# A change to a kernel

A Trainium2 kernel in raw Bass. Each change is traced through the code before it is run; then its result is given, and at the end why.

## The inputs

From the reference program:

~~~python
D_MODEL = 2048
BATCH = 1
SEQ = 256
DEPTH = 2
DEC_BATCH = 8
DEC_SEQ = 4
PAST_LEN = 1024
PAGE_SIZE = 128
D_A = D_MODEL // 2
A_GROUPS = 8
A_CHUNK = 128
B_HEADS = 8
B_HEAD_DIM = (D_MODEL // 2) // B_HEADS
D_B = B_HEADS * B_HEAD_DIM
MOBA_BLOCK = 256
MOBA_TOPK = 3
Q_BLOCK = 128
D_C = D_MODEL
CONV_W = 31
N_AB = (DEPTH + 1) // 2
N_CONV = DEPTH // 2
EPS = 1e-6
NEG = -1e30
kernel_name = 'hybrid_chunkmlp_moba_conformer_decode_step'
_drawn_inputs = setup_inputs
def setup_inputs(seed: int = 0) -> dict:
    key = jax.random.key(seed)
    ks = jax.random.split(key, 32)
    f = jnp.float32
    n_pages = PAST_LEN // PAGE_SIZE
    n_phys = (DEC_BATCH * n_pages * 5) // 4
    nrm = lambda k, s, sc: jax.random.normal(k, s, f) * sc
    d_ab_in = 3 * D_A + 4 * D_B
    perm = jax.random.permutation(ks[5], n_phys)[:DEC_BATCH * n_pages]
    return {
        'x_prompt': nrm(ks[0], (BATCH, SEQ, D_MODEL), 1.0),
        'x_sample': nrm(ks[1], (DEC_BATCH, DEC_SEQ, D_MODEL), 1.0),
        'cache_b_k': nrm(ks[2], (N_AB, n_phys, PAGE_SIZE, B_HEADS, B_HEAD_DIM), 1.0),
        'cache_b_v': nrm(ks[3], (N_AB, n_phys, PAGE_SIZE, B_HEADS, B_HEAD_DIM), 1.0),
        'state_c_conv': nrm(ks[4], (N_CONV, DEC_BATCH, CONV_W - 1, D_C), 0.5),
        'page_table': perm.reshape(DEC_BATCH, n_pages).astype(jnp.int32),
        'c_prompt': nrm(ks[6], (BATCH, D_MODEL), 1.0),
        'c_sample': nrm(ks[7], (DEC_BATCH, D_MODEL), 1.0),
        'ada_w': nrm(ks[8], (DEPTH, D_MODEL, 3 * D_MODEL), 0.5 * D_MODEL ** -0.5),
        'ada_b': nrm(ks[9], (DEPTH, 3 * D_MODEL), 0.01),
        'norm_g': 1.0 + nrm(ks[10], (DEPTH, D_MODEL), 0.05),
        'ab_w_in': nrm(ks[11], (N_AB, D_MODEL, d_ab_in), D_MODEL ** -0.5),
        'a_ln_g': 1.0 + nrm(ks[12], (N_AB, D_A), 0.05),
        'a_ln_b': nrm(ks[13], (N_AB, D_A), 0.05),
        'a_ws': nrm(ks[14], (N_AB, A_GROUPS, A_CHUNK, A_CHUNK), A_CHUNK ** -0.5),
        'a_bs': 1.0 + nrm(ks[15], (N_AB, A_GROUPS, A_CHUNK), 0.1),
        'ab_w_out': nrm(ks[16], (N_AB, D_A + D_B, D_MODEL), (D_A + D_B) ** -0.5),
        'c_w_in': nrm(ks[17], (N_CONV, D_MODEL, 3 * D_C), D_MODEL ** -0.5),
        'c_conv_w': nrm(ks[18], (N_CONV, CONV_W, D_C), CONV_W ** -0.5),
        'c_conv_b': nrm(ks[19], (N_CONV, D_C), 0.01),
        'c_ln_g': 1.0 + nrm(ks[20], (N_CONV, D_C), 0.05),
        'c_ln_b': nrm(ks[21], (N_CONV, D_C), 0.05),
        'c_w_out': nrm(ks[22], (N_CONV, D_C, D_MODEL), D_C ** -0.5),
        'final_norm_g': 1.0 + nrm(ks[23], (D_MODEL,), 0.05),
    }
def setup_inputs(seed=0):
    import zlib
    import numpy as np
    out = dict(_drawn_inputs(seed))
    spreads = {}
    factors = {'ada_b': 3.653, 'a_bs': 5.728, 'c_conv_b': 8.0, 'c_ln_g': 8.0, 'c_ln_b': 8.0}
    for name, (base, spread) in spreads.items():
        noise = np.random.default_rng([zlib.crc32(name.encode()), seed]).standard_normal(out[name].shape)
        drawn = base * np.exp(spread * noise) if base else spread * noise
        out[name] = __import__('jax').numpy.asarray(drawn.astype(out[name].dtype))
    for name, factor in factors.items():
        out[name] = (out[name] * factor).astype(out[name].dtype)
    return out
~~~

## The kernel

This version passes the check below. Parts that the changes do not touch are left out, as marked.

~~~python
from contextlib import ExitStack
import concourse.bass as bass
from concourse import mybir
F32 = mybir.dt.float32
F32R = mybir.dt.float32r
I32 = mybir.dt.int32
ACT = mybir.ActivationFunctionType
ALU = mybir.AluOpType
AX = mybir.AxisListType
P = 128
D = 2048
KC = D // P
SEQ = 256
NS, DS = 8, 4
SR0 = SEQ
R = SEQ + NS * DS
HEADS, HD = 8, 128
# ... lines 18 to 23 left out
CW = 31
HALO = CW - 1
NC9 = 1 + NS
EPS = 1e-6
NEG = -1e30
QSCALE = HD ** -0.5
SLOPES = [2.0 ** (-8.0 * (h + 1) / HEADS) for h in range(HEADS)]
PAIRS_QKV, PAIRS_REST, PAIRS_OUT, PAIRS_AB, PAIRS_Z = 12, 16, 8, 16, 8
P_AB = PAIRS_QKV + PAIRS_REST + PAIRS_OUT
# ... lines 33 to 39 stand in the diff
def trunk(nc, x_prompt, x_sample, cache_k, cache_v, state_conv, page_table, c_prompt, c_sample, ada_w, ada_b,
          norm_g, ab_w_in, a_ln_g, a_ln_b, a_ws, a_bs, ab_w_out, c_w_in, c_conv_w, c_conv_b, c_ln_g, c_ln_b,
          c_w_out, final_norm_g, y_prompt, y_sample, k_prompt, v_prompt, k_sample, v_sample, a_v_sample,
          conv_prompt, conv_sample):
    ada_v = ada_w.rearrange("l (k p) n -> l p k n", p=P)
    win_v = ab_w_in[0].rearrange("(k p) n -> p k n", p=P)
# ... lines 46 to 50 left out
    xp_v = x_prompt[0]
    xs_v = x_sample.rearrange("s i d -> (s i) d")
# ... lines 53 to 59 left out
    with ExitStack() as ctx:
        def sb(name, shape, dt=F32):
            return ctx.enter_context(nc.sbuf_tensor(name, shape, dt))
        def sem(name):
            return ctx.enter_context(nc.semaphore(name))
        XT = sb("XT", [P, KC, R])
        HH = sb("HH", [P, KC, R], F32R)
        HL = sb("HL", [P, KC, R], F32R)
        NACT = 56 * R
        ACTS = sb("ACTS", [P, NACT])
        WRAW = sb("WRAW", [P, 4, 4, 256])
        WHI = sb("WHI", [P, 4, 4, 256], F32R)
        WLO = sb("WLO", [P, 4, 4, 256], F32R)
        XR = sb("XR", [P, 4, 2048])
        CT = sb("CT", [P, KC, 32])
        ADA = sb("ADA", [P, 48, NC9])
        VT = sb("VT", [P, 208])
        IDENT = sb("IDENT", [P, P])
        ONES = sb("ONES", [P, P])
        SCR = sb("SCR", [P, 3 * R])
        CWT = sb("CWT", [P, KC, CW])
        RT = sb("RT", [P, 4])
        PS = ctx.enter_context(nc.psum_tensor("PS", [P, 8, 512], F32))
        ACC = [0, 1, 2, 3]
# ... lines 84 to 90 stand in the diff
        V_ALNG, V_ALNB = VT[:, 32:40], VT[:, 40:48]
        V_CB, V_CLNG, V_CLNB = VT[:, 48:64], VT[:, 64:80], VT[:, 80:96]
        V_FIN = VT[:, 96:112]
        V_ADAB = VT[:, 112:208]
        def A(lo, n, parts=P):
            return ACTS[0:parts, lo:lo + n]
        def chunks(first, n):
            return A(first * R, n * R).rearrange("p (c r) -> p c r", r=R)
        Q, K, V = chunks(0, 8), chunks(8, 8), chunks(16, 8)
        U, VA = chunks(32, 8), chunks(40, 8)
        KSM = A(15744, 160)
# ... lines 102 to 106 left out
        QROW, SLROW, SLOFF = KSM[:, 90:91], KSM[:, 91:92], KSM[:, 92:96]
        OMASK = KSM[:, 96:160].rearrange("p (b n) -> p b n", b=2)
# ... lines 109 to 117 stand in the diff
        ROWSEED = A(13824, P)
# ... lines 119 to 142 left out
        GP = SEQ + HALO + NS * EXPOS
        GLU = A(0, KC * GP).rearrange("p (c n) -> p c n", n=GP)
        Y = HF
        STROW = [GLU[0:120, :, HALO + P * t:HALO + P * t + P] for t in range(2)]
        EX = A(HOFF + KC * R, EXPOS * TAPROWS).rearrange("p (o l) -> p o l", l=TAPROWS)
# ... lines 148 to 154 stand in the diff
        s_setup_pe = sem("setup_transposed")
        s_setup_cp = sem("setup_copied")
        s_silu, s_crow = sem("cond_silu"), sem("cond_loaded")
# ... lines 158 to 164 left out
            "final_by_dve", "y_stored"))
# ... lines 166 to 175 stand in the diff
        s_act, s_dve, s_pool = sem("act_chain"), sem("dve_chain"), sem("pool_chain")
        s_stat, s_root = sem("statistic_ready"), sem("root_ready")
        s_rowt, s_rowc, s_rowc2 = sem("kv_rows_turned"), sem("kv_rows_copied"), sem("kv_rows_out")
        s_qs = sem("q_scaled")
# ... lines 180 to 203 left out
        xt_tr, xt_cp, acc_part = sem("x_turned"), sem("x_copied"), sem("partial_sums_taken")
        x_sq, x_diag, x_rb, s_sc = sem("x_row_squares"), sem("x_factors_spread"), sem("x_factors_summed"), sem("scale_ready")
        s_cw, s_cwt = sem("conv_weights_loaded"), sem("conv_weights_turned")
        s_xn = sem("x_times_factor")
# ... lines 208 to 215 left out
        def link(eng, who, ins):
            chain_n[who] += 1
            ins.then_inc(chain_sem[who], 1)
            eng.wait_ge(chain_sem[who], chain_n[who])
        def bc(ap, shape):
            return ap.to_broadcast(shape)
        def part(ap):
            return ap.rearrange("p c (s i) -> p c s i", i=DS)
        def store(eng, dst, src):
# ... lines 225 to 232 stand in the diff
                return win_v, 4 * (i % 4), 256 * col
# ... lines 234 to 243 stand in the diff
                act.wait_ge(w_used, i - 3)
            act.activation(WHI[:, i % 4], WRAW[:, i % 4], ACT.Copy).then_inc(w_hi, 1)
        def lo(eng, i):
            c = i % 4
            eng.wait_ge(w_hi, i + 1)
            eng.tensor_tensor(WLO[:, c], WRAW[:, c], WHI[:, c].bitcast(F32), ALU.subtract).then_inc(w_lo[c], 1)
        def product(pe, i, kk, n, k, banks, start, stop, read=None):
            c, out = i % 4, PS[:, banks[n], 0:R]
            whi, wlo = WHI[:, c, kk, n * P:(n + 1) * P], WLO[:, c, kk, n * P:(n + 1) * P]
            first = pe.matmul(out, whi, HH[:, k, :], start=start, stop=False)
            if read is not None:
                first.then_inc(read, 1)
            pe.matmul(out, whi, HL[:, k, :], start=False, stop=False)
            return pe.matmul(out, wlo, HH[:, k, :], start=False, stop=stop)
# ... lines 258 to 264 stand in the diff
                pe.wait_ge(w_lo[i % 4], i // 4 + 1)
            last = product(pe, i, kk, g % 2, 4 * c + kk, bank_pair(job), c == 0 and kk == 0, c == 3 and kk == 3, read)
            if g == 7:
                last.then_inc(w_used, 1)
        def rest_chunk(pe, n):
            for g in range(8):
                rest_part(pe, n, g)
# ... lines 272 to 278 stand in the diff
                pe.wait_ge(s_hl, KC + k + 1)
                for n in range(2):
                    last = product(pe, i, kk, n, k, bank_pair(q), h == 0 and kk == 0, h == 1 and kk == 3)
            last.then_inc(w_used, 1)
            if block is not None:
                ada_sum(pe, 16 + block, block, M1)
        def load_pair(sp, p, w_v, col):
            for c in range(4):
                sp.wait_ge(w_lo[c], p)
                sp.dma_start(WRAW[:, c], w_v[:, 4 * c:4 * c + 4, col:col + 256]).then_inc(w_raw[c], 16)
# ... lines 289 to 294 left out
        def products(pe, p, parity, inputs, turn=None):
            pe.wait_ge(acc_free, JO + p - 1)
            for c in range(4):
# ... lines 298 to 303 left out
                last.then_inc(w_used, 1)
                if c == 1 and turn is not None:
                    final_turn(pe, turn)
        def need(x, c):
            return 32 * min(x, 16) + 64 * max(0, min(x, 32) - 16) + 32 * max(0, x - 32)
# ... lines 309 to 315 stand in the diff
                             ada_v[layer, :, k:k + 2, col:col + 512]).then_inc(x_rdy[c], 16)
        def load_ada4(sp, x, a):
            for c in range(4):
                load_ada(sp, x, a, c)
        def ada_quarter(pe, x, a, bank, c):
            if a and c == 0:
                pe.wait_ge(ada_done, a)
            pe.wait_ge(x_rdy[c], need(x + 1, c))
            for kk in range(4):
                src = XR[:, c, kk * 512:(kk + 1) * 512].rearrange("p (m j b) -> p j m b", m=4, j=4)
                for j in range(4):
                    dst = PS[32 * j:32 * j + 32, bank, 0:P].rearrange("p (m b) -> p m b", m=4)
                    last = pe.matmul(dst, CT[:, 4 * c + kk, :], src[:, j],
                                     start=c == 0 and kk == 0, stop=c == 3 and kk == 3)
            last.then_inc(x_used[c], 1)
        def ada_sum(pe, x, a, bank, between=None):
            for c in range(4):
                ada_quarter(pe, x, a, bank, c)
# ... lines 334 to 376 stand in the diff
            link(dve, "dve", dve.tensor_tensor(sc, sc, bc(V_NORM[:, 16 * layer:16 * layer + 16].unsqueeze(2), [P, 16, NC9]), ALU.mult))
        def add_gated(dve, used, parity, n, seq):
            dve.wait_ge(w_used, used)
# ... lines 380 to 390 left out
            dve.tensor_tensor(xs, acc, xs, ALU.add).then_inc(s_res, 1)
            dve.wait_ge(s_res, seq + 1)
            dve.sem_inc(acc_free, 1)
        def root(act, n):
            act.wait_ge(s_stat, n)
            act.activation(RB, RB, ACT.Sqrt).then_inc(s_root, 1)
        def lo_part(dve, src, k, dst, count):
# ... lines 398 to 409 stand in the diff
                            (a_ln_b.rearrange("l (k p) -> (l k) p", p=P), 8),
                            (c_conv_b.rearrange("l (k p) -> (l k) p", p=P), 16),
# ... lines 412 to 441 stand in the diff
                pe.wait_ge(xt_cp, k - 3)
            for t, rows in ((0, P), (1, P), (2, NS * DS)):
# ... lines 444 to 522 stand in the diff
                link(dve, "dve", dve.tensor_scalar(OTMP[:, b, :], IOTA4, QROW, None, ALU.is_le))
            link(dve, "dve", dve.tensor_tensor(OTMP, OTMP, OMASK, ALU.mult))
            link(dve, "dve", dve.tensor_scalar(OTMP, OTMP, -NEG, NEG, ALU.mult, ALU.add))
            for n in range(NBLK):
                dve.tensor_scalar(SLOFF[:, n:n + 1], SLROW, float(BLOCK * n), None, ALU.mult)
# ... lines 528 to 551 stand in the diff
            pool.affine_select(out=IDENT[:], in_=IDENT[:], compare_op=ALU.not_equal, fill=1.0, base=0,
                               pattern=[[-1, P]], channel_multiplier=1).then_inc(s_ident, 1)
            pool.memset(ONES[:], 1.0).then_inc(s_ident, 1)
            pool.memset(RT[:, 3:4], EPS)
            pool.memset(RT[:, 0:3], 1.0).then_inc(s_ident, 1)
# ... lines 557 to 569 left out
                    last = pool.memset(OMASK[32 * j:32 * j + 32, b, DS * s:DS * s + DS], 1.0)
# ... lines 571 to 576 stand in the diff
                                         allow_small_or_imprecise_dtypes=True))
            pool.affine_select(out=PMASK[:, 0:P], in_=PMASK[:, 0:P], compare_op=ALU.is_ge, fill=-1e33, base=0,
                               pattern=[[-1, P]], channel_multiplier=1)
# ... lines 580 to 653 stand in the diff
# ... lines 654 to 656 left out
        def row_fill(pe, f):
            t, rt, half = FILLS[f]
            rows = P if rt < 2 else NS * DS
# ... lines 660 to 715 left out
        def prompt_out(pe, g):
# ... lines 717 to 724 left out
            pe.matmul(PS[:, M3, P:2 * P], v0, pt[:, P:2 * P], start=True, stop=False)
# ... lines 726 to 740 stand in the diff
            pe.wait_ge(ada_done, 12)
# ... lines 742 to 801 left out
        def prompt_take(dve, g):
            dve.wait_ge(s_po, g + 1)
            dve.tensor_copy(Q[:, g, 0:SEQ], PS[:, M3, 0:SEQ]).then_inc(s_pf, 1)
        def prompt_dve(dve):
            row_copy(dve, 7).then_inc(s_rowc2, 1)
# ... lines 807 to 816 stand in the diff
# ... lines 817 to 899 left out
        def k_pe(pe):
# ... lines 901 to 930 left out
# ... lines 931 to 937 stand in the diff
            act.wait_ge(zt_rdy, x + 1)
            act.sem_inc(acc_free, 1)
# ... lines 940 to 960 left out
        def row_exp(act, b):
            act.wait_ge(s_max, b + 1)
            act.activation(SROW, SROW, ACT.Exp, bias=NMAX, accum_out=ZSUM).then_inc(s_exp, 1)
        def k_act(act):
            act.wait_ge(s_kv, 16 * 5)
            act.wait_ge(s_po, HEADS)
            for u in range(8):
                for c in range(4):
                    k_save(act, u, c, 0)
                    if c % 2 == 0:
                        hi(act, 67 + 2 * u + c // 2)
# ... lines 972 to 978 stand in the diff
# ... lines 979 to 1163 left out
                    last.then_inc(g_vt, 1)
# ... lines 1165 to 1171 stand in the diff
            act.wait_ge(w_used, 109 + k // 4)
            act.wait_ge(zt_use, 5 + k // 2)
            act.activation(HH[:, k, :], VA[:, k, :], ACT.Copy).then_inc(s_hh, 1)
# ... lines 1175 to 1212 left out
        def mix_samples(dve):
# ... lines 1214 to 1216 left out
            for s in range(DS):
# ... lines 1218 to 1222 left out
                if s:
                    link(dve, "dve", dve.tensor_tensor(MIXS[:, :, :, s:], MIXS[:, :, :, s:], MIXT[:, :, :, s:], ALU.add))
# ... lines 1225 to 1231 stand in the diff
            va = VA[:, 2 * x:2 * x + 2, :]
# ... lines 1233 to 1433 left out
        def norm1_act(act):
# ... lines 1435 to 1446 left out
            act.wait_ge(w_used, 4 * P_AB)
            for k in range(KC):
                if k == 2:
                    state_copy(act, 5)
                if k == 4:
                    hi(act, 4 * P_AB + 2)
                    state_copy(act, 6)
                    state_copy(act, 7)
                if k == 8:
                    hi(act, 4 * P_AB + 3)
                act.wait_ge(s_hf, 4 + (k + 1 if k < 4 else k // 4 + 4))
                act.activation(HH[:, k, :], HF[:, k, :], ACT.Identity, bias=ADA[:, k, 0:1]).then_inc(s_hh, 1)
        def norm1_dve(dve):
            rb = PS[:, M2, 0:R]
            dve.wait_ge(s_root, 3)
            dve.reciprocal(rb, RB).then_inc(s_stat, 1)
            dve.wait_ge(s_stat, 3)
            def samples(q):
                hs = HF[:, 4 * q:4 * q + 4, SR0:R]
# ... lines 1466 to 1792 left out
        def out1_dve(dve):
# ... lines 1794 to 1817 left out
            dst, src, rows, rt = row_view(9)
            dve.tensor_scalar(dst, src, RT[:, 0:1], None, ALU.mult).then_inc(f_end0, 1)
            dve.tensor_scalar(YROW[2][:, 0:1536], YROW[2][:, 0:1536], RT[0:NS * DS, 2:3], None, ALU.mult)
            dst, src, rows, rt = row_view(11)
            dve.tensor_scalar(dst, src, RT[0:rows, 2:3], None, ALU.mult).then_inc(f_end0, 1)
        def out1_pool(pool):
# ... lines 1824 to 1827 left out
            for s in range(NS):
# ... lines 1829 to 1844 stand in the diff
# ... lines 1845 to 1976 left out
~~~

## The check

Each version is built for the chip and then run in the instruction-level simulator with its race detector on. The run must end, and the outputs must be finite and agree with the reference within bounds. A version can fail by a data race, a semaphore race, a deadlock, NaN or inf, wrong values, a read of memory that it has not written, or a refusal by the build. The simulator fills memory that was never written with NaN and refuses most reads of bytes that still belong to an earlier tile. The race detector takes semaphore waits and drains, with what follows from them, as order. Queue order serves between TensorE's matmuls and transposes, except in the row-tile case below; on another engine it does not order a compute instruction's write after an earlier compute instruction's read, whatever the distance. It also counts as data races, when nothing orders them, two engines on one PSUM bank and 32-partition quadrant, reads included; two matmuls from different row tiles of one tiling mode into one bank and quadrant; and two Pool instructions in which different Q7 cores both read or both write the same 16 partitions, the cores being counted from each operand's start partition. A wait on an engine's compute instruction covers its earlier compute instructions. Most reads of SBUF or PSUM bytes last written under another tensor's name are refused, padding included.

## Change 1, to the kernel above

~~~diff
--- before.py
+++ after.py
@@ -33,7 +33,9 @@
 P_Z = P_AB + PAIRS_AB
 P_OUT1 = P_Z + PAIRS_Z
 NQKV = 4 * PAIRS_QKV
-JO = NQKV + 16 + 16 - P_AB
+NPART = 2 * NQKV
+JO = NPART + 16 + 16 - P_AB
+QKV_ORDER = (4, 5, 6, 7, 0, 1, 2, 3, 8, 9, 10, 11)
 X_AB, A_AB = 36, 20
 TAPROWS = 72
 EXPOS = HALO + DS
@@ -84,7 +86,6 @@
         M0, M1, M2, M3 = 4, 5, 6, 7
         RB = SCR[:, 0:R]
         SQ = [SCR[:, R:2 * R], SCR[:, 2 * R:3 * R]]
-        ADAS = SCR[:, R:R + 512]
         ADAT = SCR[:, R:R + P]
         RZ = RT[:, 0:2]
         V_NORM = VT[:, 0:32]
@@ -109,9 +110,9 @@
         PST = A(15904, 16)
         PTAB = A(16064, 64, 1).bitcast(I32)
         XROW = [A(0, D), A(2048, D), A(4096, D, 32)]
-        CROW = A(6144, D, 32)
+        CONDS, CONDP = A(7424, P), A(7552, P, KC)
         VROWS1, VROWS2 = A(8192, P, 112), A(8320, P, 96)
-        CWROW = A(4608, CW * P, KC)
+        CWROW = A(6912, 512, 124).rearrange("p (t c) -> p t c", t=4)
         HOFF = KC * (SEQ + HALO + NS * EXPOS)
         HF = A(HOFF, KC * R).rearrange("p (c r) -> p c r", r=R)
         DIAG = A(13536, R)
@@ -148,7 +149,7 @@
         Z = XR[:].rearrange("p a n -> p (a n)")[:, 0:KC * R].rearrange("p (c r) -> p c r", r=R)
         YROW = [A(HOFF, D), A(HOFF + D, D), A(HOFF + 2 * D, D, 32)]
         s_rows = [sem(f"rows_loaded{t}") for t in range(3)]
-        s_cz = sem("crow_zeroed")
+        s_cz = sem("cond_zeroed")
         s_vec = sem("vectors_loaded")
         s_ptab = sem("page_table_loaded")
         s_ident = sem("identity_built")
@@ -166,10 +167,10 @@
         w_raw = [sem(f"w_raw{c}") for c in range(4)]
         w_lo = [sem(f"w_lo{c}") for c in range(4)]
         w_hi, w_used = sem("w_hi"), sem("w_used")
-        acc_free = sem("acc_free")
+        acc_free, s_half = sem("acc_free"), sem("half_chunk_done")
         x_rdy = [sem(f"x_rdy{c}") for c in range(4)]
         x_used = [sem(f"x_used{c}") for c in range(4)]
-        ada_cp, ada_tr, ada_part, ada_done = sem("ada_copied"), sem("ada_turned"), sem("ada_reduced"), sem("ada_done")
+        ada_tr, ada_done = sem("ada_turned"), sem("ada_done")
         s_sq, s_sqmm, va_sum = sem("squares_ready"), sem("squares_summed"), sem("va_chunks_added")
         s_pen = sem("penalty_added")
         s_hf, s_hh, s_hl = sem("rows_normalised"), sem("input_hi"), sem("input_lo")
@@ -225,8 +226,6 @@
             eng.dma_start(dst, src).then_inc(s_out, 16)
             OUTS[0] += 1
         def w_src(i):
-            if i < 48:
-                return win_v, 4 * (i // 12), 256 * (12 + i % 12)
             if i < 112:
                 r = (i - 48) // 4
                 col = (4 + r, 24 + r - 4, r - 8, 8 + r - 12)[r // 4]
@@ -234,10 +233,17 @@
             x, h = (i - 112) // 2 % 8, (i - 112) % 2
             return wout_v, 8 * ((i - 112) // 16) + 4 * h, 256 * x
         def w_load(sp, i):
-            c, (view, k, col) = i % 4, w_src(i)
+            c = i % 4
             if i >= 4:
                 sp.wait_ge(w_lo[c], i // 4)
-            sp.dma_start(WRAW[:, c], view[:, k:k + 4, col:col + 256]).then_inc(w_raw[c], 16)
+            if i < NQKV:
+                k, col = 2 * (i // 6), 256 * (12 + QKV_ORDER[2 * (i % 6)])
+                sp.dma_start(halves(WRAW, c), win_v[:, k:k + 2, col:col + 512]).then_inc(w_raw[c], 16)
+            else:
+                view, k, col = w_src(i)
+                sp.dma_start(WRAW[:, c], view[:, k:k + 4, col:col + 256]).then_inc(w_raw[c], 16)
+        def halves(w, c):
+            return w[:, c].rearrange("p k n -> p (k n)").rearrange("p (k n) -> p k n", k=2)
         def hi(act, i):
             act.wait_ge(w_raw[i % 4], 16 * (i // 4) + 16)
             if i >= 4:
@@ -258,7 +264,7 @@
         def bank_pair(job):
             return ACC[0:2] if job % 2 == 0 else ACC[2:4]
         def rest_part(pe, n, g, read=None):
-            i, job, c, kk = 48 + n, 48 + n // 4, n % 4, g // 2
+            i, job, c, kk = 48 + n, NPART + n // 4, n % 4, g // 2
             if g == 0:
                 if c == 0:
                     pe.wait_ge(acc_free, job - 1)
@@ -272,7 +278,7 @@
         def out_chunk(pe, y, block=None):
             i, q, h = 112 + y, y // 2, y % 2
             if h == 0:
-                pe.wait_ge(acc_free, 64 + q - 1)
+                pe.wait_ge(acc_free, NPART + 16 + q - 1)
             pe.wait_ge(w_lo[i % 4], i // 4 + 1)
             for kk in range(4):
                 k = 8 * (q // 8) + 4 * h + kk
@@ -309,7 +315,13 @@
         def load_ada(sp, x, a, c):
             if x:
                 sp.wait_ge(x_used[c], x)
-            layer, col = (0, 512 * (a // 2 + 4 * (a % 2))) if a < 8 else (0, 512 * a) if a < 12 else (1, 512 * (a - 12))
+            if a < 8:
+                for part_of in range(2):
+                    col = D * part_of + 256 * a
+                    sp.dma_start(XR[:, c, :].rearrange("p (k n) -> p k n", k=4)[:, :, 256 * part_of:256 * part_of + 256],
+                                 ada_v[0, :, 4 * c:4 * c + 4, col:col + 256]).then_inc(x_rdy[c], 16)
+                return
+            layer, col = (0, 512 * a) if a < 12 else (1, 512 * (a - 12))
             for half in range(2):
                 k = 4 * c + 2 * half
                 sp.dma_start(XR[:, c, half * 1024:(half + 1) * 1024].rearrange("p (k n) -> p k n", k=2),
@@ -334,43 +346,19 @@
                 if between is not None:
                     between(c)
         def ada_home(dve, x, a, bank):
-            b, layer = (a // 2 + 4 * (a % 2), 0) if a < 8 else (a, 0) if a < 12 else (a - 12, 1)
             dve.wait_ge(x_used[3], x + 1)
             dve.transpose(ADAT, PS[:, bank, 0:P]).then_inc(ada_tr, 1)
             dve.wait_ge(ada_tr, a + 1)
+            if a < 8:
+                dst, bias = (t.rearrange("p (t c) r -> p t c r", t=2)[:, :, 2 * a:2 * a + 2] for t in
+                             (ADA[:, 0:32, :], bc(V_ADAB[:, 0:32].unsqueeze(2), [P, 32, NC9])))
+                src = ADAT.rearrange("p (t c r) -> p t c r", t=2, c=2)[:, :, :, 0:NC9]
+                dve.tensor_tensor(dst, src, bias, ALU.add).then_inc(ada_done, 1)
+                return
+            b, layer = (a, 0) if a < 12 else (a - 12, 1)
             bias = V_ADAB[:, 48 * layer + 4 * b:48 * layer + 4 * b + 4]
             dve.tensor_tensor(ADA[:, 4 * b:4 * b + 4, :], ADAT.rearrange("p (m r) -> p m r", m=4)[:, :, 0:NC9],
                               bc(bias.unsqueeze(2), [P, 4, NC9]), ALU.add).then_inc(ada_done, 1)
-        def first_sum(pe, x, a, bank, between=None):
-            if a:
-                pe.wait_ge(ada_done, a)
-            for c in range(4):
-                pe.wait_ge(x_rdy[c], need(x + 1, c))
-                for kk in range(4):
-                    last = pe.matmul(PS[32 * kk:32 * kk + 32, bank, :], CT[:, 4 * c + kk, :],
-                                     XR[:, c, kk * 512:(kk + 1) * 512], start=c == 0, stop=c == 3)
-                last.then_inc(x_used[c], 1)
-                if between is not None:
-                    between(c)
-        def first_copy(act, x, a, bank):
-            act.wait_ge(x_used[3], x + 1)
-            if a:
-                act.wait_ge(ada_tr, a)
-            act.activation(ADAS, PS[:, bank, :], ACT.Copy).then_inc(ada_cp, 1)
-        def first_turn(pe, a):
-            pe.wait_ge(ada_cp, a + 1)
-            for m in range(4):
-                last = pe.transpose(PS[:, M1, m * P:(m + 1) * P], ADAS[:, m * P:(m + 1) * P], IDENT[:])
-            last.then_inc(ada_tr, 1)
-        def first_home(dve, a):
-            b = 4 * a
-            dve.wait_ge(ada_tr, a + 1)
-            dst = ADA[:, 4 * b:4 * b + 4, :]
-            src = PS[:, M1, :].rearrange("p (m j r) -> p m r j", m=4, j=4)[:, :, 0:NC9, :]
-            dve.tensor_reduce(dst, src, AX.X, ALU.add).then_inc(ada_part, 1)
-            dve.wait_ge(ada_part, a + 1)
-            bias = V_ADAB[:, 4 * b:4 * b + 4]
-            dve.tensor_tensor(dst, dst, bc(bias.unsqueeze(2), [P, 4, NC9]), ALU.add).then_inc(ada_done, 1)
         def scale_times_gain(dve, layer):
             sc = ADA[:, 16:32, :]
             link(dve, "dve", dve.tensor_scalar(sc, sc, 1.0, None, ALU.add))
@@ -398,12 +386,25 @@
             dve.wait_ge(s_hh, count + 1)
             dve.tensor_tensor(HL[:, dst, :], src[:, k, :], HH[:, dst, :].bitcast(F32), ALU.subtract).then_inc(s_hl, 1)
         def start_act(act):
-            act.wait_ge(s_cz, 1)
-            act.dma_start(CROW[0:1, :], c_prompt).then_inc(s_crow, 16)
-            act.dma_start(CROW[1:NC9, :], c_sample).then_inc(s_crow, 16)
-            act.dma_start(XROW[0], xp_v[0:P]).then_inc(s_rows[0], 16)
-            act.dma_start(XROW[1], xp_v[P:2 * P]).then_inc(s_rows[1], 16)
-            act.dma_start(XROW[2], xs_v).then_inc(s_rows[2], 16)
+            act.dma_start(CONDS, c_sample.rearrange("s (k p) -> (s k) p", p=P)).then_inc(s_crow, 16)
+            act.dma_start(CONDP, c_prompt.rearrange("s (k p) -> (s k) p", p=P)).then_inc(s_crow, 16)
+            act.wait_ge(s_ident, 2)
+            act.activation(SCR[:, 0:1], ONES[:, 0:1], ACT.Silu)
+            act.wait_ge(s_crow, 32)
+            act.activation(CONDS, CONDS, ACT.Silu)
+            act.activation(CONDP, CONDP, ACT.Silu).then_inc(s_silu, 1)
+            act.wait_ge(s_ident, 3)
+            for t, rows in ((0, P), (1, P), (2, NS * DS)):
+                act.wait_ge(s_rows[t], 16)
+                if t == 2:
+                    act.wait_ge(x_sq, 1)
+                act.activation(XSQ[t], XROW[t], ACT.Square, accum_out=RT[0:rows, t:t + 1]).then_inc(x_sq, 1)
+            hi(act, 0)
+            act.wait_ge(s_stat, 1)
+            act.activation(RT[:, 0:3], RT[:, 0:3], ACT.Sqrt).then_inc(s_root, 1)
+            modulate(act, 0)
+            hi(act, 1)
+        def small_loads(sp):
             at = 0
             for t, rows in ((norm_g.rearrange("l (k p) -> (l k) p", p=P), 32),
                             (a_ln_g.rearrange("l (k p) -> (l k) p", p=P), 8),
@@ -412,30 +413,12 @@
                             (c_ln_g.rearrange("l (k p) -> (l k) p", p=P), 16),
                             (c_ln_b.rearrange("l (k p) -> (l k) p", p=P), 16),
                             (final_norm_g.rearrange("(k p) -> k p", p=P), 16)):
-                act.dma_start(VROWS1[at:at + rows, :], t).then_inc(s_vec, 16)
+                sp.dma_start(VROWS1[at:at + rows, :], t).then_inc(s_vec, 16)
                 at += rows
-            act.dma_start(VROWS2, ada_b.rearrange("l (k p) -> (l k) p", p=P)).then_inc(s_vec, 16)
-            act.dma_start(PTAB, page_table.rearrange("(a s) t -> a (s t)", a=1)).then_inc(s_ptab, 16)
-            act.wait_ge(s_crow, 32)
-            act.activation(CROW, CROW, ACT.Silu).then_inc(s_silu, 1)
-            act.wait_ge(s_ident, 3)
-            for t, rows in ((0, P), (1, P), (2, NS * DS)):
-                act.wait_ge(s_rows[t], 16)
-                if t == 2:
-                    act.wait_ge(x_sq, 1)
-                act.activation(XSQ[t], XROW[t], ACT.Square, accum_out=RT[0:rows, t:t + 1]).then_inc(x_sq, 1)
-            act.wait_ge(s_stat, 1)
-            act.activation(RT[:, 0:3], RT[:, 0:3], ACT.Sqrt).then_inc(s_root, 1)
-            first_copy(act, 0, 0, M0)
-            hi(act, 0)
-            act.wait_ge(xt_tr, KC)
-            act.wait_ge(s_setup_pe, 2)
-            act.dma_start(CWROW.rearrange("k (w p) -> k w p", p=P),
-                          c_conv_w[0].rearrange("w (k p) -> k w p", p=P)).then_inc(s_cw, 16)
-            first_copy(act, 1, 1, M0)
-            modulate4(act, 0)
-            for i in range(1, 4):
-                hi(act, i)
+            sp.dma_start(VROWS2, ada_b.rearrange("l (k p) -> (l k) p", p=P)).then_inc(s_vec, 16)
+            sp.dma_start(CWROW, c_conv_w[0].rearrange("w (k p) -> (w k) p", p=P).rearrange("(t r) p -> r t p", t=4)
+                         ).then_inc(s_cw, 16)
+            sp.dma_start(PTAB, page_table.rearrange("(a s) t -> a (s t)", a=1)).then_inc(s_ptab, 16)
         XSQ = [A(HOFF, D), A(HOFF + D, D), A(HOFF, D, NS * DS)]
         def x_turn(pe, k):
             if k >= 4:
@@ -444,79 +427,91 @@
                 last = pe.transpose(PS[:, ACC[k % 4], t * P:t * P + rows], XROW[t][:, k * P:(k + 1) * P],
                                     IDENT[0:rows, 0:rows])
             last.then_inc(xt_tr, 1)
+        def keep_warm(pe, bank, count):
+            for _ in range(count):
+                pe.matmul(PS[:, bank, 0:P], ONES[:], ONES[:], start=True, stop=True)
         def start_pe(pe):
-            pe.wait_ge(s_ident, 3)
+            pe.wait_ge(s_ident, 2)
+            keep_warm(pe, M1, 12)
             pe.wait_ge(s_silu, 1)
-            for k in range(KC):
-                last = pe.transpose(PS[:, M3, k * 32:(k + 1) * 32], CROW[:, k * P:(k + 1) * P], IDENT[0:32, 0:32])
-            last.then_inc(s_setup_pe, 1)
+            pe.transpose(PS[:, M3, 0:P], CONDS, IDENT[:])
+            pe.transpose(PS[:, M3, P:P + KC], CONDP, IDENT[0:KC, 0:KC]).then_inc(s_setup_pe, 1)
+            keep_warm(pe, M1, 16)
+            for t in range(3):
+                pe.wait_ge(s_rows[t], 16)
+            for k in range(8):
+                x_turn(pe, k)
             pe.wait_ge(s_setup_cp, 1)
-            def between(c):
-                if c == 2:
-                    for t in range(3):
-                        pe.wait_ge(s_rows[t], 16)
-                    for k in range(4):
-                        x_turn(pe, k)
-            first_sum(pe, 0, 0, M0, between)
-            for k in range(4, 8):
+            ada_quarter(pe, 0, 0, M0, 0)
+            for k in range(8, 13):
+                x_turn(pe, k)
+            ada_quarter(pe, 0, 0, M0, 1)
+            for k in range(13, KC):
                 x_turn(pe, k)
             pe.wait_ge(s_vec, 8 * 16)
             pe.transpose(PS[:, M2, 0:112], VROWS1, IDENT[0:112, 0:112])
             pe.transpose(PS[:, M2, 112:208], VROWS2, IDENT[0:96, 0:96]).then_inc(s_setup_pe, 1)
-            for k in range(8, KC):
-                x_turn(pe, k)
-            first_turn(pe, 0)
             pe.wait_ge(s_consts, 1)
-            pe.wait_ge(s_setup_cp, 2)
-            pe.transpose(PS[:, M2, 0:P], ROWSEED, IDENT[:]).then_inc(s_setup_pe, 1)
+            pe.transpose(PS[:, M2, 256:384], ROWSEED, IDENT[:]).then_inc(s_setup_pe, 1)
             pe.wait_ge(x_diag, 1)
             for t, rows in ((0, P), (1, P), (2, NS * DS)):
                 last = pe.matmul(PS[:, M3, t * P:t * P + rows], ONES[0:rows, :], DIAG[0:rows, t * P:t * P + rows],
                                  start=True, stop=True)
             last.then_inc(x_rb, 1)
-            first_sum(pe, 1, 1, M0)
-            first_turn(pe, 1)
+            ada_quarter(pe, 0, 0, M0, 2)
+            pe.wait_ge(s_cw, 16)
+            for t in range(4):
+                last = pe.transpose(PS[:, M1, 124 * t:124 * t + 124], CWROW[:, t, :], IDENT[0:124, 0:124])
+            last.then_inc(s_cwt, 1)
+            ada_quarter(pe, 0, 0, M0, 3)
+            pe.wait_ge(xt_cp, KC)
+            keep_warm(pe, ACC[3], 24)
         def x_copy(dve, k):
             dve.wait_ge(xt_tr, k + 1)
             dve.tensor_copy(XT[:, k, :], PS[:, ACC[k % 4], 0:R]).then_inc(xt_cp, 1)
-        def x_scaled(dve, kg):
-            ks = slice(4 * kg, 4 * kg + 4)
-            dve.tensor_tensor(HF[:, ks, :], XT[:, ks, :], bc(RB.unsqueeze(1), [P, 4, R]), ALU.mult).then_inc(s_xn, 1)
+        def x_scaled(dve, k, n):
+            ks = slice(k, k + n)
+            dve.tensor_tensor(HF[:, ks, :], XT[:, ks, :], bc(RB.unsqueeze(1), [P, n, R]), ALU.mult).then_inc(s_xn, n)
         def start_dve(dve):
-            dve.memset(CROW, 0.0).then_inc(s_cz, 1)
+            dve.memset(CT[:], 0.0).then_inc(s_cz, 1)
             dve.wait_ge(s_setup_pe, 1)
-            dve.tensor_copy(CT[:], PS[:, M3, :].rearrange("p (k c) -> p k c", c=32)).then_inc(s_setup_cp, 1)
-            for k in range(8):
+            dve.wait_ge(s_cz, 1)
+            dve.tensor_copy(CT[:, :, 1:NC9], PS[:, M3, 0:P].rearrange("p (s k) -> p k s", k=KC))
+            dve.tensor_copy(CT[:, :, 0:1], PS[:, M3, P:P + KC].unsqueeze(2)).then_inc(s_setup_cp, 1)
+            for k in range(12):
                 x_copy(dve, k)
-            dve.wait_ge(s_setup_pe, 2)
-            dve.tensor_copy(VT[:], PS[:, M2, 0:208]).then_inc(s_setup_cp, 1)
             dve.wait_ge(x_sq, 3)
             link(dve, "dve", dve.tensor_scalar(RT[:, 0:3], RT[:, 0:3], 1.0 / D, EPS, ALU.mult, ALU.add))
             dve.reciprocal(RT[:, 0:3], RT[:, 0:3]).then_inc(s_stat, 1)
-            for k in range(8, KC):
+            for k in range(12, KC):
                 x_copy(dve, k)
             dve.wait_ge(s_root, 1)
             for t, rows in ((0, P), (1, P), (2, NS * DS)):
                 last = dve.tensor_scalar(DIAG[0:rows, t * P:t * P + rows], IDENT[0:rows, 0:rows], RT[0:rows, t:t + 1], None,
                                          ALU.mult)
             last.then_inc(x_diag, 1)
-            first_home(dve, 0)
-            dve.wait_ge(s_setup_pe, 3)
-            dve.tensor_copy(QROW, PS[:, M2, 0:1])
-            link(dve, "dve", dve.tensor_copy(SLROW, PS[:, M2, 32:33]))
+            dve.wait_ge(s_setup_pe, 2)
+            link(dve, "dve", dve.tensor_copy(VT[:], PS[:, M2, 0:208]))
+            sb1 = V_ADAB[:, 16:32]
+            dve.tensor_scalar(sb1, sb1, 1.0, None, ALU.add).then_inc(s_setup_cp, 1)
             dve.wait_ge(x_rb, 1)
             link(dve, "dve", dve.tensor_copy(RB, PS[:, M3, 0:R]))
             dve.wait_ge(xt_cp, KC)
-            x_scaled(dve, 0)
-            first_home(dve, 1)
-            scale4(dve, 0)
-            for k in range(4):
+            x_scaled(dve, 0, 2)
+            dve.wait_ge(s_setup_pe, 3)
+            dve.tensor_copy(QROW, PS[:, M2, 256:257])
+            link(dve, "dve", dve.tensor_copy(SLROW, PS[:, M2, 288:289]))
+            dve.wait_ge(s_cwt, 1)
+            dve.tensor_copy(CWT[:], PS[:, M1, 0:KC * CW].rearrange("p (w k) -> p k w", k=KC)).then_inc(s_setup_cp, 1)
+            dve.wait_ge(s_setup_cp, 3)
+            ada_home(dve, 0, 0, M0)
+            scale(dve, 0)
+            lows(dve, 0)
+            lo(dve, 1)
+            x_scaled(dve, 2, 2)
+        def lows(dve, a):
+            for k in (2 * a, 2 * a + 1):
                 lo_part(dve, HF, k, k, k)
-            for i in range(1, 4):
-                lo(dve, i)
-            for kg in range(1, 4):
-                x_scaled(dve, kg)
-            own_mask(dve)
         def own_mask(dve):
             dve.wait_ge(s_consts, 2)
             for b in range(2):
@@ -528,24 +523,23 @@
             for b in range(2):
                 last = dve.scalar_tensor_tensor(OMASK[:, b, :], IOTA4, SLROW, OTMP[:, b, :], ALU.mult, ALU.add)
             last.then_inc(s_setup_cp, 1)
-        def scale4(dve, kg):
-            ks = slice(4 * kg, 4 * kg + 4)
-            sc = ADA[:, 16 + 4 * kg:20 + 4 * kg, :]
-            dve.wait_ge(ada_done, 2 * kg + 2)
-            link(dve, "dve", dve.tensor_scalar(sc, sc, 1.0, None, ALU.add))
-            dve.tensor_tensor(sc, sc, bc(V_NORM[:, ks].unsqueeze(2), [P, 4, NC9]), ALU.mult).then_inc(s_sc, 1)
-            dve.wait_ge(s_sc, kg + 1)
-            dve.wait_ge(s_xn, kg + 1)
+        def scale(dve, a):
+            ks = slice(2 * a, 2 * a + 2)
+            sc = ADA[:, 16 + 2 * a:18 + 2 * a, :]
+            dve.wait_ge(ada_done, a + 1)
+            dve.tensor_tensor(sc, sc, bc(V_NORM[:, ks].unsqueeze(2), [P, 2, NC9]), ALU.mult).then_inc(s_sc, 1)
+            dve.wait_ge(s_sc, a + 1)
+            dve.wait_ge(s_xn, 2 * a + 2)
             hs = part(HF[:, ks, SR0:R])
-            link(dve, "dve", dve.tensor_tensor(hs, hs, bc(sc[:, :, 1:NC9].unsqueeze(3), [P, 4, NS, DS]), ALU.mult))
-            dve.tensor_tensor(hs, hs, bc(ADA[:, ks, 1:NC9].unsqueeze(3), [P, 4, NS, DS]), ALU.add).then_inc(s_hf, 1)
-        def modulate4(act, kg):
-            act.wait_ge(s_sc, kg + 1)
-            act.wait_ge(s_xn, kg + 1)
-            for k in range(4 * kg, 4 * kg + 4):
+            link(dve, "dve", dve.tensor_tensor(hs, hs, bc(sc[:, :, 1:NC9].unsqueeze(3), [P, 2, NS, DS]), ALU.mult))
+            dve.tensor_tensor(hs, hs, bc(ADA[:, ks, 1:NC9].unsqueeze(3), [P, 2, NS, DS]), ALU.add).then_inc(s_hf, 1)
+        def modulate(act, a):
+            act.wait_ge(s_sc, a + 1)
+            act.wait_ge(s_xn, 2 * a + 2)
+            for k in (2 * a, 2 * a + 1):
                 link(act, "act", act.activation(HF[:, k, 0:SEQ], HF[:, k, 0:SEQ], ACT.Identity,
                                                 bias=ADA[:, k, 0:1], scale=ADA[:, 16 + k, 0:1]))
-                act.wait_ge(s_hf, kg + 1)
+                act.wait_ge(s_hf, a + 1)
                 act.activation(HH[:, k, :], HF[:, k, :], ACT.Copy).then_inc(s_hh, 1)
         def start_pool(pool):
             link(pool, "pool", pool.memset(IDENT[:], 0.0))
@@ -571,6 +565,8 @@
             link(pool, "pool", last)
             pool.sem_inc(s_consts, 1)
             lo(pool, 0)
+            for i in range(6, NQKV):
+                lo(pool, i)
             pool.wait_ge(s_hl, KC)
             pool.iota(PMASK[:, 0:P], [[1, P]], base=0, channel_multiplier=-1, allow_small_or_imprecise_dtypes=True)
             link(pool, "pool", pool.iota(PMASK[:, P:384], [[1, 2 * P]], base=-P, channel_multiplier=-1,
@@ -580,74 +576,91 @@
             pool.affine_select(out=PMASK[:, P:384], in_=PMASK[:, P:384], compare_op=ALU.is_ge, fill=-1e33, base=P,
                                pattern=[[-1, 2 * P]], channel_multiplier=1).then_inc(s_pm, 1)
         PART_SETS = [ACC[0:2], ACC[2:4], [M2, M3]]
-        SUM_AT = {3: 2, 8: 3, 13: 4, 19: 5, 25: 6, 31: 7, 37: 8, 41: 9, 45: 10}
-        def part_set(i):
-            return PART_SETS[i % 3 if i < NQKV - PAIRS_QKV else i % 2]
+        SUM_AT = {4: 1, 9: 2, 14: 3, 19: 4, 24: 5, 29: 6, 34: 7, 38: 8, 42: 9, 46: 10}
+        SINGLE = NPART - PAIRS_QKV
+        def part_set(q):
+            return PART_SETS[q % 3 if q < SINGLE else q % 2]
         def part_products(pe, i):
-            kg, j = i // PAIRS_QKV, i % PAIRS_QKV
-            if i >= 3:
-                pe.wait_ge(acc_free, i - 2 if i < NQKV - PAIRS_QKV + 2 else i - 1)
-            pe.wait_ge(w_lo[i % 4], i // 4 + 1)
-            for kk in range(4):
-                if j == 0:
-                    pe.wait_ge(s_hl, 4 * kg + kk + 1)
-                for n in range(2):
-                    last = product(pe, i, kk, n, 4 * kg + kk, part_set(i), kk == 0, kk == 3)
-            last.then_inc(w_used, 1)
+            g, c = i // 6, i % 4
+            whi, wlo = halves(WHI, c), halves(WLO, c)
+            pe.wait_ge(w_lo[c], i // 4 + 1)
+            for pair in range(2):
+                q = 2 * i + pair
+                if q >= 3:
+                    pe.wait_ge(acc_free, q - 2 if q < SINGLE + 2 else q - 1)
+                for kk in range(2):
+                    k = 2 * g + kk
+                    if i % 6 == 0:
+                        pe.wait_ge(s_hl, k + 1)
+                    for n in range(2):
+                        out = PS[:, part_set(q)[n], 0:R]
+                        at = slice((2 * pair + n) * P, (2 * pair + n + 1) * P)
+                        pe.matmul(out, whi[:, kk, at], HH[:, k, :], start=kk == 0, stop=False)
+                        pe.matmul(out, whi[:, kk, at], HL[:, k, :], start=False, stop=False)
+                        last = pe.matmul(out, wlo[:, kk, at], HH[:, k, :], start=False, stop=kk == 1)
+                last.then_inc((s_half, w_used)[pair], 1)
             if i in SUM_AT:
                 ada_sum(pe, SUM_AT[i], SUM_AT[i], M0)
-        def part_out(dve, i):
-            kg, j = i // PAIRS_QKV, i % PAIRS_QKV
-            dve.wait_ge(w_used, i + 1)
-            dst = A(2 * j * R, 2 * R).rearrange("p (c r) -> p c r", r=R)
-            src = PS[:, part_set(i)[0]:part_set(i)[0] + 2, 0:R]
-            if kg == 0:
-                dve.tensor_copy(dst, src).then_inc(acc_free, 1)
-            else:
-                if j < 2:
-                    dve.wait_ge(acc_free, PAIRS_QKV * kg)
-                dve.tensor_tensor(dst, src, dst, ALU.add).then_inc(acc_free, 1)
+        def part_view(q):
+            j = QKV_ORDER[q % PAIRS_QKV]
+            return (A(2 * j * R, 2 * R).rearrange("p (c r) -> p c r", r=R),
+                    PS[:, part_set(q)[0]:part_set(q)[0] + 2, 0:R])
+        def part_first(act, q):
+            act.wait_ge((s_half, w_used)[q % 2], q // 2 + 1)
+            dst, src = part_view(q)
+            act.activation(dst, src, ACT.Copy).then_inc(acc_free, 1)
+        def part_add(dve, q):
+            dve.wait_ge((s_half, w_used)[q % 2], q // 2 + 1)
+            if q % PAIRS_QKV == 0:
+                dve.wait_ge(acc_free, q)
+            dst, src = part_view(q)
+            dve.tensor_tensor(dst, src, dst, ALU.add).then_inc(acc_free, 1)
         def qkv_pe(pe):
             for i in range(NQKV):
                 part_products(pe, i)
-                if i == 4:
-                    pe.wait_ge(s_cw, 16)
-                    pe.wait_ge(acc_free, 3)
-                    for w in range(CW):
-                        last = pe.transpose(PS[:, M3, w * KC:(w + 1) * KC], CWROW[:, w * P:(w + 1) * P], IDENT[0:KC, 0:KC])
-                    last.then_inc(s_cwt, 1)
-                    pe.wait_ge(s_setup_cp, 4)
                 if i >= 45:
-                    pe.wait_ge(acc_free, 44)
+                    pe.wait_ge(acc_free, SINGLE + 4)
                     row_fill(pe, 2 * (i - 45))
                     row_fill(pe, 2 * (i - 45) + 1)
         def qkv_act(act):
             for i in range(NQKV):
-                hi(act, i + 4)
-                if i in (8, 20, 32):
-                    modulate4(act, i // PAIRS_QKV + 1)
+                if i < 6:
+                    part_first(act, 2 * i)
+                    hi(act, i + 2)
+                    part_first(act, 2 * i + 1)
+                if 5 <= i < 8:
+                    hi(act, 2 * i - 2)
+                    hi(act, 2 * i - 1)
+                elif i >= 8:
+                    hi(act, i + 4)
+                if i in SUM_AT and SUM_AT[i] < 8:
+                    modulate(act, SUM_AT[i])
                 if i >= 45:
                     row_copy(act, 2 * (i - 45)).then_inc(s_rowc, 1)
         def qkv_dve(dve):
             for i in range(NQKV):
-                kg, j = i // PAIRS_QKV, i % PAIRS_QKV
-                part_out(dve, i)
-                lo(dve, i + 4)
-                if i == 3:
-                    dve.wait_ge(s_cwt, 1)
-                    dve.tensor_copy(CWT[:], PS[:, M3, 0:KC * CW].rearrange("p (w k) -> p k w", k=KC)).then_inc(s_setup_cp, 1)
-                if i == 8 or i - 1 in SUM_AT and i != 9:
-                    a = SUM_AT[i if i == 8 else i - 1]
+                if i < 4:
+                    lo(dve, i + 2)
+                    if i < 3:
+                        x_scaled(dve, 4 * i + 4, 4)
+                    else:
+                        own_mask(dve)
+                if i >= 6:
+                    part_add(dve, 2 * i)
+                    part_add(dve, 2 * i + 1)
+                if i >= 44:
+                    lo(dve, i + 4)
+                if i in SUM_AT:
+                    a = SUM_AT[i]
                     ada_home(dve, a, a, M0)
-                    if i in (8, 20, 32):
-                        scale4(dve, kg + 1)
-                if kg < 3 and 9 <= j <= 10:
-                    for k in (4 * kg + 2 * j - 14, 4 * kg + 2 * j - 13):
-                        lo_part(dve, HF, k, k, k)
-                if 40 <= i < 44:
-                    q = Q[:, 2 * (i - 40):2 * (i - 40) + 2, :]
-                    dve.wait_ge(acc_free, i - 3)
-                    dve.tensor_scalar(q, q, QSCALE, None, ALU.mult).then_inc(s_qs, 1)
+                    if a < 8:
+                        scale(dve, a)
+                        lows(dve, a)
+                if i == 46:
+                    dve.wait_ge(acc_free, SINGLE + 8)
+                    for j in range(4):
+                        q = Q[:, 2 * j:2 * j + 2, :]
+                        dve.tensor_scalar(q, q, QSCALE, None, ALU.mult).then_inc(s_qs, 1)
                 if i >= 45:
                     row_copy(dve, 2 * (i - 45) + 1).then_inc(s_rowc2, 1)
         FILLS = [(K, 2, 0), (K, 2, 1), (K, 0, 0), (K, 0, 1), (K, 1, 0), (K, 1, 1),
@@ -726,15 +739,15 @@
             pe.matmul(PS[:, M3, P:2 * P], v1, pt[:, 2 * P:384], start=False, stop=True).then_inc(s_po, 1)
         def prompt_pe(pe):
             rest_chunk(pe, 0)
-            pe.wait_ge(acc_free, 46)
+            pe.wait_ge(acc_free, NPART - 2)
             row_fill(pe, 6)
             row_fill(pe, 7)
             rest_chunk(pe, 1)
             row_fill(pe, 8)
-            pe.wait_ge(acc_free, 48)
+            pe.wait_ge(acc_free, NPART)
             row_fill(pe, 9)
+            rest_chunk(pe, 2)
             ada_sum(pe, 11, 11, M1)
-            rest_chunk(pe, 2)
             row_fill(pe, 10)
             row_fill(pe, 11)
             rest_chunk(pe, 3)
@@ -807,10 +820,10 @@
             lo(dve, 52)
             row_copy(dve, 9).then_inc(s_rowc2, 1)
             lo(dve, 53)
-            ada_home(dve, 11, 11, M1)
             row_copy(dve, 11).then_inc(s_rowc2, 1)
             link(dve, "dve", dve.memset(QM, 0.0))
             mask_q(dve, 1)
+            ada_home(dve, 11, 11, M1)
             lo(dve, 54)
             va_out(dve, 0)
             dve.wait_ge(s_pm, 1)
@@ -931,7 +944,7 @@
             k_scores(pe, 7, 3)
         def silu_zt(act, job, x):
             act.wait_ge(w_used, 48 + 4 * (job - 47))
-            act.wait_ge(acc_free, job)
+            act.wait_ge(acc_free, NQKV + job)
             if x:
                 act.wait_ge(zt_use, x)
             act.activation(ZT, PS[:, bank_pair(job)[0]:bank_pair(job)[0] + 2, 0:R], ACT.Silu).then_inc(zt_rdy, 1)
@@ -972,7 +985,7 @@
                     k_save(act, u, c, 2)
                     if u < 2 and c % 2:
                         x = 2 * u + c // 2
-                        act.wait_ge(acc_free, 49 + x)
+                        act.wait_ge(acc_free, NPART + 1 + x)
                         act.activation(VA[:, 2 * x:2 * x + 2, :], VA[:, 2 * x:2 * x + 2, :], ACT.Gelu_apprx_tanh).then_inc(g_act, 1)
                     if u in (2, 4, 6) and c == 0:
                         silu_zt(act, 51 + u // 2, u // 2 - 1)
@@ -1165,7 +1178,7 @@
         def gelu_u(act, x):
             job = 56 + x
             act.wait_ge(w_used, 48 + 4 * (job - 47))
-            act.wait_ge(acc_free, job)
+            act.wait_ge(acc_free, NQKV + job)
             act.activation(U[:, 2 * x:2 * x + 2, :], PS[:, bank_pair(job)[0]:bank_pair(job)[0] + 2, 0:R],
                            ACT.Gelu_apprx_tanh).then_inc(acc_free, 1)
         def ya_hi(act, k):
@@ -1225,7 +1238,7 @@
             link(dve, "dve", dve.tensor_tensor(vs, MIXS, bc(BSB[:, :, 0:DS].unsqueeze(2), [P, GC, NS, DS]), ALU.add))
         def times_u(dve, x):
             va = VA[:, 2 * x:2 * x + 2, :]
-            dve.wait_ge(acc_free, 57 + x)
+            dve.wait_ge(acc_free, NPART + 9 + x)
             dve.wait_ge(g_mr, 4)
             link(dve, "dve", dve.tensor_tensor(va, va, U[:, 2 * x:2 * x + 2, :], ALU.mult))
         def times_za(dve, x):
@@ -1829,16 +1842,25 @@
                 store(pool, conv_sample[0, s, HALO - DS:HALO, :], CPROW[HALO + DS * s:HALO + DS * s + DS])
         @block.sync
         def _(sp):
+            sp.dma_start(XROW[0], xp_v[0:P]).then_inc(s_rows[0], 16)
+            sp.dma_start(XROW[1], xp_v[P:2 * P]).then_inc(s_rows[1], 16)
+            sp.dma_start(XROW[2], xs_v).then_inc(s_rows[2], 16)
+            small_loads(sp)
+            w_load(sp, 0)
             load_ada4(sp, 0, 0)
-            w_load(sp, 0)
-            load_ada4(sp, 1, 1)
-            i = 1
-            for a, upto in ((2, 5), (3, 11), (4, 16), (5, 21), (6, 27), (7, 33), (8, 39), (9, 45), (10, 49), (11, 53),
+            w_load(sp, 1)
+            w_load(sp, 2)
+            i = 3
+            for a, upto in ((1, 3), (2, 9), (3, 14), (4, 19), (5, 24), (6, 29), (7, 34), (8, 39), (9, 43), (10, 47), (11, 51),
                             (12, 57), (13, 60), (14, 63), (15, 66)):
                 while i < upto:
                     w_load(sp, i)
                     i += 1
-                load_ada4(sp, a, a)
+                for c in range(4):
+                    load_ada(sp, a, a, c)
+                    if a < 11 and c < 3:
+                        w_load(sp, i)
+                        i += 1
             for i in range(66, 69):
                 w_load(sp, i)
             sp.wait_ge(s_ptab, 16)
~~~

### Trace

1. Hunks in order.
- Constants: NPART = 96, JO re-based, QKV_ORDER added.
- Views: ADAS removed; CROW replaced by CONDS and CONDP; CWROW becomes [124, 4, 128].
- Semaphores: `s_half` added; `ada_cp` and `ada_part` dropped.
- `w_src`, `w_load`, `halves`: QKV weights arrive as 2 k-rows by 512 columns, in the slots WRAW[:, i%4].
- `rest_part`, `out_chunk`, `silu_zt`, `gelu_u`, `times_u`, `k_act`: acc_free thresholds shifted by 48.
- `load_ada`, `ada_home`: the first eight ada blocks carry 256 shift and 256 scale columns. The `first_*` functions are removed.
- `start_act`, `small_loads`, `start_pe`, `start_dve`: the start is reordered over banks M0 to M3, with `s_setup_pe`, `s_setup_cp`, `s_cwt` and `x_diag`.
- `scale`, `modulate`: two chunks at a time.
- `start_pool`: the Pool engine takes `lo` for 6 to 47.
- `part_*`, `qkv_pe`, `qkv_act`, `qkv_dve`: 96 half products; ACT copies the first twelve and VectorE adds the rest.
- `prompt_*`: ada 11 moved. Sync queue: new load order.

2. Weight view. For i = 0: k = 0 and col = 256*(12+4), 512 wide, so blocks 4 and 5. For i = 7: k = 2 and block pair 6,7. For i = 47: k = 14 and pair 10,11. `part_view(q)` takes `QKV_ORDER[q % 12]`, and q = 2i+pair gives the same pair members. Destinations match the weights.

3. Accumulator sets. q = 3 waits acc_free 1, so part 0 has been taken. q = 84 uses set 0, last used by q = 81, and waits 82. q = 85 uses set 1, last used by q = 82, and waits 83. q = 86 uses set 0, last used by q = 84, and waits q-1 = 85. Part q-3 or q-2 is therefore always out. acc_free gets ACT's increments for 0 to 11, then VectorE's; `if q % PAIRS_QKV == 0: dve.wait_ge(acc_free, q)` holds q = 12 until all twelve are in. No mixed increment there.

4. JO: before, 48+32-36 = 44; now 96+32-36 = 92, up by 48, the number of extra parts. `rest_part` has job = 96 + n//4 and waits job-1. Parity is unchanged because 48 is even. `silu_zt` waits 48+job, which agrees.

5. Start, bank M2. Is the row-seed transpose ordered against the copy of the vectors? The PE queue runs `pe.transpose(PS[:, M2, 112:208], ...).then_inc(s_setup_pe, 1)`, taking s_setup_pe to 2. It then runs `pe.wait_ge(s_consts, 1)` and `pe.transpose(PS[:, M2, 256:384], ROWSEED, IDENT[:])`. The removed code had `pe.wait_ge(s_setup_cp, 2)` before that transpose, which held it until VT had been copied. Only s_consts, a Pool increment, remains.

6. VectorE's side: `dve.wait_ge(s_setup_pe, 2)`, then `dve.tensor_copy(VT[:], PS[:, M2, 0:208])`. The value 2 does not cover the third increment. The copy stands after `x_diag` is incremented, and PE waits x_diag only after the row-seed transpose, so that wait orders nothing between these two. VectorE's earlier waits (xt_tr 16, x_sq, s_root) concern PE work before the transpose. No path runs from the row-seed transpose to the copy, or back.

7. The columns are disjoint (0:208 and 256:384), but both lie in bank M2 on all four quadrants. The Trainium skill's PSUM page states that a TensorE write and a VectorE access collide on one bank and quadrant even at disjoint columns, and that ordering must be kept by bank and quadrant. This is a data race on the printed lines.

8. Other start accesses. M3 is written by the condition transposes, copied to CT, then written with the row factors after `x_diag`, which VectorE increments after that copy. This closes. `CWT` reads M1 after `s_cwt`; the warm matmuls on M1 come from PE itself, in queue order. QROW reads M2 after s_setup_pe 3, which is closed. `CT` is zeroed and `dve.wait_ge(s_cz, 1)` precedes its copies.

9. ACT's `hi` sequence. start_act gives 0 and 1. In qkv_act, i = 0 to 5 gives hi(i+2) = 2 to 7. At i = 5 the second branch gives 2*5-2 = 8 and 9. At i = 6 it gives 10 and 11. At i = 7 it gives 12 and 13. At i = 8 the last branch gives i+4 = 12, and at i = 9 it gives 13. Are 12 and 13 really issued twice? The branch bound is `5 <= i < 8`, which includes 7, so yes.

10. Effect. The first hi(12) takes w_hi to 13, and Pool's `lo(12)` waits exactly `w_hi, 13`, then reads WHI[:, 0] and WRAW[:, 0]. The second hi(12) waits w_raw[0] 64 and w_used 9, both already met by the first. It rewrites WHI[:, 0] with nothing ordering it after Pool's read or PE's product 12. It also rereads WRAW[:, 0], which the load of 16 may replace after w_lo[0] reaches 4.

11. The count then runs two ahead. The second hi(12) raises w_hi to 15, which is what `lo(14)` waits for, although hi(14) has not run. Pool can then subtract a stale WHI[:, 2] and write WLO[:, 2] under product 10. That is a second, independent race.

12. `w_lo` increments pass in the first layer between VectorE (1 to 5, 48 to 143) and Pool (0, 6 to 47). For 4 after 0, hi(4) waits w_used 1, and product 0 waited for lo(0), so the hand-over itself is ordered wherever w_hi is true.

13. Progress: product 6 needs s_hl 4. `lows(dve, 1)` runs at i = 4 after ada block 1, and modulate(1) on ACT is at i = 4 after hi(6), which needs w_used 3. No cycle shows here.

14. Weighing. The earliest fault is the M2 bank shared by the row-seed transpose and the VT copy with no order, caused by the dropped wait. The repeated hi(12) and hi(13) come later and would give races as well, with wrong values behind them. Forecast: the race detector reports a data race.

Verdict before the run: it fails with a data race (chance of passing: 3 in 100).

### Result

The version failed with a data race.

~~~text
PsumBankConflict: PSUM bank conflict (core 0): DVE READ(PS) and the earlier PE WRITE(PS) both use PSUM bank 6, partitions 0-31, and nothing orders them: the earlier instruction is PE instruction #113 and engine DVE is only synchronized with PE instructions through #112.
Prior Instruction I-3535 :  PE Matmult wait:S[k_constants]>=1 out=[dt.float32@PS_set+3328:[[4096, 128], [1, 128]]] in=[dt.float32@IDENT_set:[[128, 128], [1, 128]], dt.float32@ACTS_set+13824:[[16128, 128], [1, 128]]] start_tensor_calc=True stop_tensor_calc=True is_transpose=True tile_size=(128, 128) tile_position=(0, 0)  update:S[setup_transposed]++1
Current Instruction I-15970 : DVE TensorCopy wait:S[setup_transposed]>=2 out=[dt.float32@VT_set:[[208, 128], [1, 208]]] in=[dt.float32@PS_set+3072:[[4096, 128], [1, 208]]]  update:S[dve_chain]++1
~~~

## Trying a fix

Steps 5 to 7 found this fault: DVE's VT read, with `S[setup_transposed]>=2`, covers PE only through #112, while the row-seed transpose is #113 on bank 6, M2. A wait for 3 orders them. The duplicate conversions of steps 9 to 11 are mended too.

~~~diff
--- before.py
+++ after.py
@@ -491,5 +491,5 @@
                                          ALU.mult)
             last.then_inc(x_diag, 1)
-            dve.wait_ge(s_setup_pe, 2)
+            dve.wait_ge(s_setup_pe, 3)
             link(dve, "dve", dve.tensor_copy(VT[:], PS[:, M2, 0:208]))
             sb1 = V_ADAB[:, 16:32]
@@ -629,5 +629,5 @@
                     hi(act, i + 2)
                     part_first(act, 2 * i + 1)
-                if 5 <= i < 8:
+                if 5 <= i < 7:
                     hi(act, 2 * i - 2)
                     hi(act, 2 * i - 1)
~~~

With 3 the VT copy follows every start transpose in M2. PE reaches the third increment before it waits for `x_diag`, so no cycle arises. The bound 7 leaves conversions 8 to 11 at i = 5 and 6, and 12 onward from i = 8, each once. Load 12 precedes the third ada block, so that wait can end. The remaining risk is a further fault among the many rewritten orders or in left-out lines. Chance of passing: 75 in 100.

The patched version failed with a data race.

~~~text
RaceCondition: Single-core race (core 0)
WRITE(ACTS) without proper synchronization with prior op READ(ACTS) which is Activation instruction #370, but this WRITE is only synchronized with Activation instructions through #364.
Prior Instruction I-15138 : ACT Activation wait:S[rows_normalised]>=5 out=[dt.float32r@HH_set:[[4608, 128], [1, 288]]] in=[dt.float32@ACTS_set+8928:[[16128, 128], [1, 288]], dt.float32@ADA_set:[[432, 128], [1, 1]], 1, 0] func=ActivationFunctionType.Identity  update:S[input_hi]++1
Current Instruction I-17302 : DVE TensorTensor wait:S[statistic_ready]>=3 out=[dt.float32@ACTS_set+9184:[[16128, 128], [288, 4], [1, 32]]] in=[dt.float32@ACTS_set+9184:[[16128, 128], [288, 4], [1, 32]], dt.float32@PS_set+3328:[[4096, 128], [0, 4], [1, 32]]] op=AluOpType.mult  update:S[dve_chain]++1
~~~

### A second try, on top of the first

The M2 conflict is gone; a second fault that it hid now shows. The ACT read of HF chunk 0 waits for `rows_normalised` 5, and the DVE multiply at ACTS 9184, which is HF[:, 0:4, 256:288] times bank 6, has no order after it. The ACT line is that of `norm1_act`, `4 + (k + 1 ...)` at k = 0. Its base 4 stood for the first layer's four `scale4` increments of `s_hf`. The change made `scale` run for a = 0 to 7, so the first layer leaves 8, and 5 to 8 are met before the second layer has normalised anything. ACT then reads rows that DVE still has to rewrite. The repair has to raise the base to 8. The eight increments must stay, since `modulate` waits for a + 1. Waits in left-out lines cannot be checked.

~~~diff
--- before.py
+++ after.py
@@ -1468,5 +1468,5 @@
                 if k == 8:
                     hi(act, 4 * P_AB + 3)
-                act.wait_ge(s_hf, 4 + (k + 1 if k < 4 else k // 4 + 4))
+                act.wait_ge(s_hf, 8 + (k + 1 if k < 4 else k // 4 + 4))
                 act.activation(HH[:, k, :], HF[:, k, :], ACT.Identity, bias=ADA[:, k, 0:1]).then_inc(s_hh, 1)
         def norm1_dve(dve):
~~~

With base 8, chunk 0 waits for 9, the first increment of the second layer, and the last chunks wait for 15, where 11 was reached before with four fewer increments. The total therefore still meets every wait, and no deadlock is expected. The counts of `s_hh` and `s_hl` stay at 16 after the first layer's `modulate` and `lows`. The risk is another absolute threshold on `s_hf`, `s_sc` or `s_xn` in the left-out lines, or a later order fault. Chance of passing: 77 in 100.

The patched version passed the check.

The run confirms the order on M2 and the new base 8 together with the bound 7; no run tested the bound alone, and the patched version was not run on a chip. The patch cures both faults. It gives up only the chance of copying VT before the row-seed transpose. "Load 12 precedes the third ada block" miscounts: load 12 comes before block a = 3, the fourth. The total of 15 rests on increments in left-out lines. The later wait for 3 before the QROW copy is now redundant.

## Why change 1 failed

Two engines on one PSUM bank and quadrant need an order even at disjoint columns; the check's rules say so, and so does the Trainium skill's PSUM page. Before the change, `pe.wait_ge(s_setup_cp, 2)` held the row-seed transpose until VT was copied.

The second fault follows another rule: a threshold on a running semaphore includes all increments of earlier phases, so a change in their number must move each later threshold. Before the change, the first layer's four increments matched the base in `norm1_act`.

A run on a chip can go wrong at the first fault: that page reports, for a TensorE write meeting a VectorE read in one bank and quadrant, an error status and mostly wrong reads, disjoint columns included. Whether the two meet in time here is not run.

The trace in hindsight. The forecast was right. Steps 5 to 7 decided it. One detail of step 6 is loose: `x_sq` and `s_root` are raised by ACT, not PE. `x_sq` follows no x turn, and `s_root` follows PE work only through VectorE's earlier copies (those into CT and the first twelve of x), whose transposes stand before the row-seed transpose, so the step's conclusion stands.

The repeated `hi(12)` and `hi(13)` of steps 9 to 11 recount correctly. The first message stops before them and their effect was not run alone. The patched version issues each conversion once.

The trace missed a later place: `scale` raises `s_hf` eight times where `scale4` raised it four, yet `norm1_act` still added 4. The run after the first try showed it as a data race on the normalised rows, and the patched version adds 8.

To carry over. When a change drops a wait between an engine's read of a PSUM bank and a later TensorE write to that bank, check that the reader's semaphore value covers that write or that another wait orders it, even when the columns are disjoint. When a change alters how often a semaphore is raised, recount each later threshold on it, in lines outside the change too.
